# A change to a kernel

A Trainium2 kernel in raw Bass. Each change is traced through the code before it is run; then its result is given, and at the end why.

## The inputs

From the reference program:

~~~python
D_MODEL = 1024
BATCH = 1
SEQ = 512
DEPTH = 1
GRID_W = 64
CTX_LEN = 256
MIX_W = D_MODEL
GDN_W = MIX_W // 2
GDN_DK = 128
GDN_DV = 128
GDN_HEADS = GDN_W // GDN_DV
SSM_W = MIX_W - GDN_W
SSM_HEADDIM = 64
SSM_HEADS = SSM_W // SSM_HEADDIM
SSM_GROUPS = 2
SSM_STATE = 128
SHORT_CONV = 3
CHUNK = 64
D_FF = ((8 * D_MODEL // 3 + 127) // 128) * 128
FFN_CONV = 3
EPS = 1e-6
GDN_SPLITS = (GDN_HEADS * GDN_DK, GDN_HEADS * GDN_DK, GDN_HEADS * GDN_DV, GDN_W, 2 * GDN_HEADS, 2 * GDN_HEADS)
SSM_SPLITS = (SSM_W, SSM_W, SSM_GROUPS * SSM_STATE, SSM_GROUPS * SSM_STATE, 2 * SSM_HEADS)
IN_DIM = sum(GDN_SPLITS) + sum(SSM_SPLITS)
GDN_CONV_CH = 2 * GDN_HEADS * GDN_DK + GDN_HEADS * GDN_DV
SSM_CONV_CH = SSM_W + 2 * SSM_GROUPS * SSM_STATE
DEPTH_2 = 2
Q_BLOCK = 128
N_A = DEPTH_2 // 2
N_B = DEPTH_2 - N_A
ALPHA = (2.0 * DEPTH_2) ** 0.25
BETA = (8.0 * DEPTH_2) ** -0.25
A_HEAD_DIM = 64
A_HEADS = D_MODEL // A_HEAD_DIM
LORA_W = 64
LORA_A = 64
LORA_G = 128
def setup_inputs(seed=0):
    out = dict(first_inputs(seed))
    for name, value in second_inputs(seed + 1).items():
        if name != "x":
            out[name + "_2"] = value
    return out
def setup_inputs(seed=0):
    import zlib
    import numpy as np
    out = dict(_drawn_inputs(seed))
    spreads = {}
    factors = {'ctx': 3.745,
     'c_ctx': 5.155,
     'b_ada': 3.844,
     'norm1_g': 2.746,
     'gdn_norm_g': 6.624,
     'ssm_conv_b': 7.277,
     'ssm_D': 35.432,
     'ssm_norm_g': 4.793,
     'norm2_g': 3.63,
     'ffn_conv_b': 8.0,
     'a_w1_2': 8.0,
     'a_w2_2': 8.0,
     'a_a0_2': 7.003,
     'a_k_k_2': 19.452,
     'a_k_a_2': 5.488,
     'a_lnx_g_2': 5.904,
     'a_lnx_b_2': 8.0,
     'b_subln_g_2': 5.179}
    for name, (base, spread) in spreads.items():
        noise = np.random.default_rng([zlib.crc32(name.encode()), seed]).standard_normal(out[name].shape)
        drawn = base * np.exp(spread * noise) if base else spread * noise
        out[name] = jnp.asarray(drawn.astype(out[name].dtype))
    for name, factor in factors.items():
        out[name] = (out[name] * factor).astype(out[name].dtype)
    return out
~~~

## The kernel

This version passes the check below. Parts that the changes do not touch are left out, as marked.

~~~python
from collections import namedtuple
from contextlib import ExitStack
import numpy as np
import concourse.bass as bass
from concourse import mybir
F32 = mybir.dt.float32
ALU = mybir.AluOpType
ACT = mybir.ActivationFunctionType
AX = mybir.AxisListType
def named(**items):
    return namedtuple("Named", list(items))(**items)
class Program:
# ... lines 13 to 15 left out
P = 128
D = 1024
KD = D // P
SEQ = 512
CTX = 256
TOK = SEQ + CTX
NCX = CTX // P
NC = TOK // P
# ... lines 24 to 36 left out
RING = 3
SLOT = 4096
VECS = [("norm1_g", 8), ("norm2_g", 8), ("final_g", 8), ("b_ada", 48), ("gdn_cw", 36), ("ssm_cw", 24),
# ... lines 40 to 46 left out
    at, out = 0, {}
# ... lines 48 to 53 left out
def const_matrices():
    p, f = np.arange(P)[:, None], np.arange(P)[None, :]
    spread = np.concatenate([np.broadcast_to(p == 32 * q, (P, P)) for q in range(4)], 1)
# ... lines 57 to 66 left out
def bucket_onehot():
# ... lines 68 to 70 left out
                 * np.float32(8)).astype(np.int32)
    b = np.where(rel > 0, 16, 0) + np.where(n < 8, n, np.minimum(large, 15))
# ... lines 73 to 83 stand in the diff
    order += [(part, i) for i in range(4) for part in ("down_a", "down_b")]
    order += [(w, i) for w in ("w_r", "w_k") for i in range(2)] + [("lora", 0)] + [("w_v", i) for i in range(2)]
    order += [("w_o", i) for i in range(2)]
# ... lines 87 to 91 left out
def build(nc, t, out):
    g = Program(nc, t, out)
    with ExitStack() as ctx:
        def sb(name, n):
            return ctx.enter_context(nc.sbuf_tensor(name, [P, n], F32))
        def sem(name):
            return ctx.enter_context(nc.semaphore(name))
        ring = sb("weight_ring", RING * SLOT)
        g.slots = [ring[:, i * SLOT:(i + 1) * SLOT] for i in range(RING)]
# ... lines 101 to 106 stand in the diff
        g.c = named(**{k: consts[:, a:a + n] for k, (a, n) in CONST_AT.items()})
        g.v = named(**{k: vecs[:, a:a + n] for k, (a, n) in VEC_AT.items()})
        g.consts, g.vecs = consts, vecs
        g.landed = [sem(f"weights_landed{i}") for i in range(RING)]
        g.acc_ready = sem("acc_ready")
        g.acc_free = sem("acc_free")
        g.ada_ready = sem("ada_ready")
        g.mod_staged = sem("mod_staged")
        g.mod_turned = sem("mod_turned")
        g.stored = sem("output_stored")
        g.groups = 0
        g.order = weight_order()
        g.release, groups, adas = [], 0, 0
# ... lines 120 to 127 left out
        g.used = 0
        for stage in STAGES:
            stage(g)
def view(g, at, *shape):
    n = int(np.prod(shape))
    v = g.arena[:, at:at + n]
    assert at + n <= 35712, (at, n)
    if len(shape) == 2:
        v = v.rearrange("p (a b) -> p a b", b=shape[1])
    if len(shape) == 3:
        v = v.rearrange("p (a b c) -> p a b c", b=shape[1], c=shape[2])
    return v
def stage_sems(g, ctx, *names):
    g.stage_no += 1
    sems = {n: ctx.enter_context(g.nc.semaphore(f"{n}_{g.stage_no}")) for n in names}
    def clear():
        for x in sems.values():
            g.nc.gpsimd.sem_clear(x)
    ctx.callback(clear)
    return named(**sems)
def stream_weights(g, sp, chunks, ahead=RING):
    end = min(g.used + chunks + ahead, len(g.order))
    for n in range(g.loaded, end):
        if n >= RING:
            sp.wait_ge(*g.release[n - RING])
        name, i = g.order[n]
        src = g.t[name][i]
        sp.dma_start(g.slots[n % RING][:, 0:src.shape[1]], src).then_inc(g.landed[n % RING], 16)
    g.loaded = end
# ... lines 157 to 164 left out
        for off, rhs, width in parts:
# ... lines 166 to 174 left out
def bcast(ap, axis, shape):
    return ap.unsqueeze(axis).to_broadcast(shape)
def group_sums(pe, banks, left, rows):
    for c in range(NC):
        mm = pe.matmul(banks[c // 4][32 * (c % 4):32 * (c % 4) + 32, 0:P], left[0],
                       rows[:, c * P:(c + 1) * P], start=left[1], stop=left[2], skip_group_check=True)
    return mm
# ... lines 182 to 188 stand in the diff
        sq = view(g, 12288, 3, TOK)
# ... lines 190 to 196 stand in the diff
        with nc.Block() as block:
# ... lines 198 to 240 stand in the diff
                act.wait_ge(s.var, 2)
                act.activation(inv[:, 0:P], inv[:, 0:P], ACT.Sqrt).then_inc(s.root, 1)
                act.activation(inv[0:64, P:2 * P], inv[0:64, P:2 * P], ACT.Sqrt).then_inc(s.root, 1)
            @block.vector
            def _(dve):
                dve.memset(cs[:, :, :], 0.0).then_inc(s.padded, 1)
                dve.wait_ge(s.sums, KD)
                parts = (inv[:, 0:P], inv[0:64, P:2 * P])
                for part, sums in zip(parts, (g.banks[0][:, 0:P], g.banks[3][0:64, 0:P])):
                    dve.tensor_scalar(part, sums, 1.0 / D, EPS, ALU.mult, ALU.add).then_inc(s.var, 1)
                for i, part in enumerate(parts):
                    dve.wait_ge(s.root, i + 1)
# ... lines 253 to 277 stand in the diff
    bank = g.banks[7]
    cols = slice((i % 4) * P, (i % 4 + 1) * P)
    for k in range(KD):
        for j in range(4):
# ... lines 282 to 295 stand in the diff
class Chain:
# ... lines 297 to 310 left out
def stage_in_proj(g):
    nc = g.nc
    tiles = []
    for name, n, both, at in (("k", 4, 1, 4), ("v", 4, 1, 8), ("q", 4, 0, 0)):
        tiles += [(name, i, both, g.v.gdn_cw, 12, at + i, None) for i in range(n)]
    for name, n, both, at in (("xs", 4, 1, 0), ("B", 2, 1, 4), ("C", 2, 0, 6)):
# ... lines 317 to 320 left out
    dst = {n: view(g, AT[n], k, w) for n, k, w in (("k", 4, TOK), ("v", 4, TOK), ("q", 4, SEQ), ("xs", 4, TOK),
# ... lines 322 to 328 stand in the diff
    raw = view(g, RAW_AT, NC, 32)
    raw_rows = view(g, 26368, 2, P)
    k, q, v, xs, B = (dst[n] for n in ("k", "q", "v", "xs", "B"))
    tok = [(view(g, AT["v_tok"], NC, 512), v, 4), (view(g, AT["xs_tok"], NC, 512), xs, 4),
           (view(g, AT["B_tok"], NC, 256), B, 2), (view(g, AT["k_tok"], NC, 512), k, 4)]
    jobs = [(*tok[i], c) for i, cs_ in ((0, range(6)), (1, range(4)), (2, range(6)), (3, range(3)), (1, (4, 5)), (3, (3, 4, 5)))
# ... lines 335 to 344 left out
    rows = [(k, sqk, i, NC, 6 * i) for i in range(4)] + [(q, sqq, i, 4, 24 + 4 * i) for i in range(4)]
    bd = [g.c.bd[:, i * P:(i + 1) * P] for i in range(4)]
# ... lines 347 to 352 left out
        first, end, at = batches[b]
        return b, (n - first) % 4, at[:, (n - first) // 4 * P:(n - first) // 4 * P + P]
# ... lines 355 to 386 stand in the diff
                def small_turned():
                    pe.wait_ge(s.rows_out, 2)
                    pe.transpose(g.banks[6][:, 256:384], raw_rows[:, 0, :], g.c.ident)
                    pe.transpose(g.banks[6][:, 384:448], raw_rows[0:64, 1, :], g.c.ident[0:64, 0:64]).then_inc(s.small_ready, 1)
# ... lines 391 to 403 left out
                def turn(j):
                    to, src, n, c = jobs[j]
# ... lines 406 to 417 left out
                def spread(i):
                    src, sq, m, n, at = rows[i]
# ... lines 420 to 422 left out
                    if 1 <= i <= 4:
                        pe.wait_ge(s.unit, i)
                    if i > 4:
                        pe.wait_ge(s.unit, max(4, i - 1))
                    for c in range(n):
                        cols = slice(spread_at(i) + c * P, spread_at(i) + (c + 1) * P)
                        b, j, norm = norm_of(at + c)
                        mm = pe.matmul(g.psum[:, cols], g.c.spread[:, j * P:(j + 1) * P], norm, start=True, stop=True)
                    mm.then_inc(s.spread, 1)
# ... lines 432 to 447 stand in the diff
                    pe.wait_ge(s.unit, 8)
                    for r, h_ in enumerate(halves):
                        pe.matmul(g.banks[5 + r][:, 0:48].rearrange("p (c n) -> p c n", c=NC), g.c.ones[h_, :],
                                  g_decay[h_, :, :], start=True, stop=True).then_inc(s.cum, 1)
# ... lines 452 to 467 stand in the diff
                            norm_sums(1)
# ... lines 469 to 473 left out
                        if (i, m) == (5, 2):
# ... lines 475 to 477 left out
                            spread(2)
                        if (i, m) == (5, 3):
# ... lines 480 to 488 stand in the diff
                            turns(16, 19)
                        if (i, m) == (6, 2):
                            turns(19, 23)
# ... lines 492 to 505 stand in the diff
                        spread(6)
                        spread(7)
                        turns(10, 13)
# ... lines 509 to 514 stand in the diff
                                       scale=gain[:, k_, side:side + 1]).then_inc(s.h_done, 1)
                def silu_of(i):
                    name, m, both = tiles[i][0:3]
                    act.wait_ge(s.conv_done, i + 1)
                    width = TOK if both else SEQ
                    act.activation(dst[name][:, m, :], acc[:, i % 3, 0:width], ACT.Silu).then_inc(s.silu_done, 1)
                def small_rows():
                    act.wait_ge(s.small_rows, 1)
                    act.activation(raw_rows[:, 0, :], g.banks[6][:, 0:P], ACT.Copy).then_inc(s.rows_out, 1)
# ... lines 524 to 537 left out
                def squares(first):
                    for i in range(first, first + 4):
                        src, sq, m, n, at = rows[i]
# ... lines 541 to 546 left out
                def copy_turned(first, end):
                    for j in range(first, end):
                        to, src, n, c = jobs[j]
                        act.wait_ge(s.turned, j + 1)
                        if j == 0:
                            act.wait_ge(s.silu_done, n_conv)
                        if j == 6:
                            act.wait_ge(s.sums, 3)
                        act.activation(to[:, c, :], g.banks[1 + 2 * (j % 2)][:, 0:n * P], ACT.Copy).then_inc(s.copied, 1)
                def gate_exponentials():
# ... lines 557 to 567 stand in the diff
                    if i >= 3:
                        act.wait_ge(s.silu_done, i - 2)
                    for off, lo, width in sides(both):
                        bias = g.v.ssm_cb[:, cb:cb + 1] if cb is not None else 0.0
                        act.activation(acc[:, i % 3, lo:lo + width], g.banks[2 * ((group0 + i) % 3) + off][:, 0:width],
                                       ACT.Identity, bias=bias,
                                       scale=cw[:, step + at:step + at + 1]).then_inc(s.centre, 1)
                    if i >= 1:
# ... lines 576 to 582 stand in the diff
                    if i == 13:
                        squares(0)
# ... lines 585 to 588 left out
                for i in range(n_conv, len(tiles)):
                    name, m = tiles[i][0:2]
                    act.wait_ge(g.acc_ready, group0 + i + 1)
# ... lines 592 to 607 left out
                act.wait_ge(s.cum_exp, 7)
            @block.vector
            def _(dve):
                def small_gates():
                    dve.wait_ge(s.small_out, 1)
                    dve.tensor_tensor(z[:, :, 0:24], raw[:, :, 0:24], bcast(g.v.dt_bias, 1, [P, NC, 24]),
                                      ALU.add).then_inc(s.small_v, 1)
                    dve.tensor_copy(z[:, :, 24:32], raw[:, :, 24:32]).then_inc(s.small_v, 1)
# ... lines 616 to 622 stand in the diff
                    dve.wait_ge(s.small_v, 4)
                    dve.scalar_tensor_tensor(decay[:, :, :], sp_[:, :, 0:24], -1.0, bcast(neg_a, 1, [P, NC, 24]),
# ... lines 625 to 647 left out
                def unit(i):
                    src, sq, m, n, at = rows[i]
                    dve.wait_ge(s.spread, i + 1)
                    dve.tensor_tensor(src[:, m, :], src[:, m, :], g.psum[:, spread_at(i):spread_at(i) + n * P],
                                      ALU.mult).then_inc(s.unit, 1)
                def take_turned(j):
                    to, src, n, c = jobs[j]
                    dve.wait_ge(s.turned, j + 1)
                    if j == 10:
# ... lines 657 to 671 stand in the diff
                        small_gates()
# ... lines 673 to 676 left out
                    dve.wait_ge(s.centre, centres)
                    for tap in (0, 2):
                        for j, (off, lo, width) in enumerate(parts):
# ... lines 680 to 690 left out
                            else:
                                ins.then_inc(s.tap, 1)
                        if tap == 0:
                            dve.wait_ge(s.tap, taps)
                    dve.wait_ge(s.conv_done, i + 1)
                    dve.engine_nop().then_inc(g.acc_free, 1)
                    if i >= 18:
                        take_sums(i - 18)
# ... lines 699 to 723 stand in the diff
def turned_halves(ap, lvl, which):
    m = 1 << lvl
    step, first = (256 + m, 0) if which == 0 else (256 - m, m)
# ... lines 727 to 757 left out
def stage_mixers(g):
# ... lines 759 to 761 left out
    B, C = view(g, AT["B"], 2, TOK), view(g, AT["C"], 2, SEQ)
# ... lines 763 to 771 left out
    t, xs = view(g, 8192, 8, 64), view(g, 8704, 8, 64)
# ... lines 773 to 776 left out
    S = [r0[:, 1024 + 1024 * i:2048 + 1024 * i].rearrange("p (b n) -> p b n", b=8) for i in (0, 1)]
# ... lines 778 to 809 left out
    with ExitStack() as ctx:
# ... lines 811 to 813 left out
        with nc.Block() as block:
            @block.sync
            def _(sp):
                pass
            @block.gpsimd
            def _(pool):
# ... lines 820 to 883 left out
                def decayed_state(i, step):
# ... lines 885 to 887 left out
                    for d, r in sides(step):
                        rows = slice(4 * d, 4 * d + 4)
# ... lines 890 to 1333 left out
        mm = pe.matmul(bank[32 * j:32 * j + 32, 0:P], g.c.ones[:, 0:32], rows[:, i * P:(i + 1) * P],
                       start=first, stop=last, skip_group_check=True)
# ... lines 1336 to 1338 left out
    for _ in range(2):
# ... lines 1340 to 1342 left out
    for _ in range(2):
# ... lines 1344 to 1359 left out
def stage_out_proj(g):
# ... lines 1361 to 1367 left out
    chunk0, group0 = g.used, g.groups
    ks = (4, 5, 6, 7, 0, 1, 2, 3)
    turn_bank = (1, 3, 1, 3, 5, 1, 3, 5)
    with ExitStack() as ctx:
        s = stage_sems(g, ctx, "x_in", "turned", "taken", "sq", "sums", "var", "root", "inv", "spread", "head_sq", "scaled", "mix",
                       "sq2", "power", "gains")
        with nc.Block() as block:
            @block.sync
            def _(sp):
                sp.dma_start(x[:, :, :], g.t["xc"][:, :, CTX:TOK]).then_inc(s.x_in, 16)
                stream_weights(g, sp, 2)
            @block.tensor
            def _(pe):
                def turn(i):
                    src = y_tok if i < 4 else o_tok
# ... lines 1383 to 1432 left out
            def _(act):
                def head_squares(c):
                    for h in range(4):
                        act.activation(junk[:, 4 * c + h, :], o_tok[:, c, h * P:(h + 1) * P], ACT.Square,
                                       accum_out=power_h[:, 4 * c + h:4 * c + h + 1]).then_inc(s.head_sq, 1)
                head_squares(0)
                for i in range(4):
                    act.wait_ge(s.taken, i + 1)
                    if i >= 2:
                        act.wait_ge(s.sums, i - 1)
                    act.activation(sq[:, i % 2, :], gated[:, i, :], ACT.Square).then_inc(s.sq, 1)
                for c in (1, 2, 3):
                    head_squares(c)
                act.wait_ge(s.var, 1)
                act.activation(inv, inv, ACT.Sqrt).then_inc(s.root, 1)
                act.wait_ge(s.var, 2)
                act.activation(inv_h, inv_h, ACT.Sqrt).then_inc(s.root, 1)
                for k in range(KD):
                    act.wait_ge(g.acc_free, group0 + k + 1)
                    if k >= 3:
                        act.wait_ge(s.power, k - 2)
                    act.activation(sq2[:, k % 2, :] if k else power, x[:, k, :], ACT.Square).then_inc(s.sq2, 1)
# ... lines 1455 to 1505 left out
        mm = pe.matmul(bank[:, j * P:(j + 1) * P], g.c.spread[:, j * P:(j + 1) * P], rows, start=True, stop=True)
# ... lines 1507 to 1520 left out
    lo, hi = slice(0, half), slice(half, SEQ)
# ... lines 1522 to 1532 left out
    chunk0, group0 = g.used, g.groups
# ... lines 1534 to 1555 left out
        s = stage_sems(g, ctx, "sums", "side", "side4", "prod", "p1", "took", "centre", "tap", "conv", "silu", "hid", "order",
                       "added", "sq", "power", *RMS_SEMS)
# ... lines 1558 to 1567 left out
            def _(sp):
                stream_weights(g, sp, ALL)
# ... lines 1570 to 1845 left out
R_AT, K_AT, V_AT = 0, 4096, 8192
# ... lines 1847 to 1850 left out
    at = [12288 + 512 * k for k in range(KD)]
    at[4], at[6], at[7] = BONUS_AT + 1024, BONUS_AT + 1536, BONUS_AT + 3072
# ... lines 1853 to 1864 left out
    chunk0, group0 = g.used, g.groups
# ... lines 1866 to 1884 left out
            def _(sp):
                sp.dma_start(lora2, g.t["lora2"]).then_inc(s.lora_in, 16)
                stream_weights(g, sp, 6)
                sp.wait_ge(s.lora_in, 16)
# ... lines 1889 to 2131 left out
    rs, ks, vs = (view(g, at, KD, SEQ) for at in (R_AT, K_AT, V_AT))
# ... lines 2133 to 2145 left out
    t, xs = view(g, 20480, 8, 64), view(g, 20992, 8, 64)
# ... lines 2147 to 2149 left out
    psum = g.psum
# ... lines 2151 to 2159 left out
        both = psum[:, :].rearrange("p (b n) -> p b n", b=8)[:, first:first + step + 1:step, :]
# ... lines 2161 to 2184 left out
            def _(sp):
                stream_weights(g, sp, 0)
# ... lines 2187 to 2630 left out
                def unit(p):
                    y = y_of(p).rearrange("p t d n -> p (t d) n")
                    dve.wait_ge(s.root, p + 1)
                    dve.reciprocal(yvar, yvar).then_inc(s.rinv, 1)
                    dve.wait_ge(s.rinv, p + 1)
                    dve.tensor_tensor(y, y, bcast(yvar, 2, [P, 8, 64]), ALU.mult).then_inc(s.hat, 1)
# ... lines 2637 to 2672 left out
                def scaled(p):
                    dve.wait_ge(s.exp, 4 * p + 4)
                    dve.tensor_tensor(by_chunk(at_)[:, :, 1:64], by_chunk(at_)[:, :, 1:64], by_chunk(e_t)[:, :, 0:63],
                                      ALU.mult).then_inc(s.prep, 1)
                    dve.tensor_tensor(by_chunk(at_)[:, :, 0], by_chunk(at_)[:, :, 0], back, ALU.mult).then_inc(s.prep, 1)
                    dve.tensor_tensor(rs[:, p, :], rs[:, p, :], e_t, ALU.mult).then_inc(s.prep, 1)
                    dve.tensor_tensor(fstep[:, p, 0:7], by_chunk(e_t)[:, 0:7, 63], emid[:, 1:8],
                                      ALU.mult).then_inc(s.f, 1)
# ... lines 2681 to 2795 left out
    mean, square, _ = norm_stats(g)
# ... lines 2797 to 2803 left out
def residual_product(g, src, begun=(), three=(0, 2, 4)):
    nc = g.nc
    x = view(g, X_AT, KD, SEQ)
    sq, shift, first = view(g, SQUARE_AT, 2, SEQ), view(g, SHIFT_AT, SEQ), view(g, FIRST_AT, P)
    total, power = view(g, TOTAL_AT, SEQ), view(g, TOTAL_AT + SEQ, SEQ)
    chunk0, group0 = g.used, g.groups
    quarters = range(4)
    banks = [g.banks[three[m % 3]] for m in range(KD)]
# ... lines 2812 to 2821 left out
            def _(sp):
                stream_weights(g, sp, 2)
# ... lines 2824 to 2852 left out
            def _(act):
                act.wait_ge(s.shift_all, 1)
                act.activation(shift, g.banks[5][:, :], ACT.Copy).then_inc(s.shift, 1)
                for k in range(KD):
                    tile_ready(act, k)
                    if k >= 3:
                        act.wait_ge(s.power, k - 2)
                    act.activation(sq[:, k % 2, :] if k else power, x[:, k, :], ACT.Square).then_inc(s.sq, 1)
# ... lines 2861 to 2902 left out
    mean, _, inv = norm_stats(g)
# ... lines 2904 to 2906 left out
    for _ in range(2):
# ... lines 2908 to 2917 left out
    _, square, inv = norm_stats(g)
# ... lines 2919 to 2942 left out
    lo, hi = slice(0, HALF), slice(HALF, SEQ)
# ... lines 2944 to 2946 left out
    chunk0, group0 = g.used, g.groups
    UP, ALL = 8, 16
    sq = [view(g, at + HALF, HALF) for at in (MLP_V_AT, 35328 - HALF)] + [g.c.lvl[:, SEQ:SEQ + HALF], view(g, MLP_S1_AT, HALF)]
    first = view(g, 35584, P)
# ... lines 2951 to 2980 left out
            def _(sp):
                stream_weights(g, sp, ALL)
# ... lines 2983 to 3275 left out
Q_AT, PROB_AT, REV_AT, O_AT = 0, 12288, 16384, 28160
LAM_AT = 32256
# ... lines 3278 to 3291 left out
    lo, hi = slice(0, HALF), slice(HALF, SEQ)
    side = [view(g, at, 4, HALF) for at in QKV_SIDE_AT]
    p1, u2, v_ = (view(g, QKV_P1_AT + 512 * n, 2, HALF) for n in range(3))
    chunk0, group0 = g.used, g.groups
# ... lines 3296 to 3313 left out
            def _(sp):
                sp.dma_start(onehot[0:32, :], g.t["onehot"]).then_inc(s.tables, 16)
                sp.dma_start(table[0:32, :], g.t["rel_bias"]).then_inc(s.tables, 16)
                sp.wait_ge(s.line_sb, 2)
                sp.dma_start(rel, line[0:NH, :]).then_inc(s.line_out, 16)
                sp.wait_ge(s.line_out, 16)
                sp.dma_start(rev[:, :, :], windows).then_inc(s.rev, 16)
                stream_weights(g, sp, ALL)
                sp.wait_ge(s.rev, 16)
# ... lines 3323 to 3410 left out
            def _(act):
                head_act(g, act, s, 1)
                act.wait_ge(s.line, 1)
                act.activation(line[0:NH, 0:512], g.banks[6][0:NH, :], ACT.Copy).then_inc(s.line_sb, 1)
                act.activation(line[0:NH, 512:640], g.banks[7][0:NH, 0:128], ACT.Copy).then_inc(s.line_sb, 1)
                for c in range(ALL):
                    act.wait_ge(s.prod, 6 * c + 1)
                    if c >= 1:
                        act.wait_ge(s.took, 6 * (c - 1) + 2)
                    act.activation(p1.rearrange("p a n -> p (a n)"), g.banks[0][:, :], ACT.Copy,
                                   scale=1.0 if c < 4 else SCALE).then_inc(s.p1, 1)
                    if c == 1:
                        act.wait_ge(s.lam, 1)
                        act.activation(lam[:, 0:2], lam[:, 0:2], ACT.Exp).then_inc(s.lam_exp, 1)
# ... lines 3425 to 3488 left out
    turned = [view(g, PROB_AT + 3072 + 512 * b, 4, P) for b in (0, 1)]
    junk = view(g, REV_AT + 4096, P)
    lam, gain = view(g, LAM_AT + 3, 1), view(g, LAM_AT + 4, 1)
# ... lines 3492 to 3504 left out
        s = stage_sems(g, ctx, "gain", "chain", "scores", "top", "max", "exp", "attn", "turned", "copied", "values", "sq",
                       "oev", "var", "root", "rinv", "scaled")
        with nc.Block() as block:
            @block.sync
            def _(sp):
                stream_weights(g, sp, 0)
# ... lines 3511 to 3689 left out
            def _(sp):
                for k in range(KD):
                    sp.wait_ge(s.normed, k + 1)
                    sp.dma_start(g.out[:, k, :], x[:, k, :]).then_inc(g.stored, 16)
                sp.wait_ge(g.stored, 16 * KD)
            @block.tensor
            def _(pe):
                head_pe(g, pe, s)
            @block.scalar
            def _(act):
                head_act(g, act, s, 3)
            @block.vector
            def _(dve):
                head_inverse(g, dve, s)
                head_tiles(g, dve, s, 0, KD)
                dve.wait_ge(s.scaled, KD)
# ... lines 3706 to 3727 left out
    w_in = i["w_in"][0]
# ... lines 3729 to 3731 left out
    zs, xs, bc = w_in[:, 2064:2576], w_in[:, 2576:3088], w_in[:, 3088:3600]
# ... lines 3733 to 3743 left out
    vecs = np.concatenate([vec[n] for n, _ in VECS], 1)
# ... lines 3745 to 3751 left out
        xc=fm(np.concatenate([i["ctx"][0], i["x"][0]], 0)), cc=np.ascontiguousarray(cc.reshape(KD, P, 2).transpose(1, 0, 2)),
        vecs=np.ascontiguousarray(vecs), consts=const_matrices(), onehot=bucket_onehot(),
        rel_bias=np.ascontiguousarray(i["rel_bias_2"]),
        w_small=np.ascontiguousarray(w_in[:, small_cols].reshape(KD, P, 32).transpose(1, 0, 2)),
        ada=tiled(i["w_ada"][0], 512), w_in=tiled(np.concatenate([k, v, q, xs, bc, zg, zs], 1), 512),
# ... lines 3757 to 3776 left out
~~~

## The check

Each version is built for the chip and then run in the instruction-level simulator with its race detector on. The run must end, and the outputs must be finite and agree with the reference within bounds. A version can fail by a data race, a semaphore race, a deadlock, NaN or inf, wrong values, a read of memory that it has not written, or a refusal by the build. The simulator fills memory that was never written with NaN and refuses most reads of bytes that still belong to an earlier tile.

## Change 1, to the kernel above

~~~diff
--- before.py
+++ after.py
@@ -73,11 +73,12 @@
     assert (b[rel <= -P] == 15).all()
     rows = np.arange(32)[:, None]
     return np.ascontiguousarray((rows == b[None, :]).astype(np.float32) - (rows == 15))
-ADAS = ((4,), (5,), (6,), (7,), (8, 9), (10, 11), ())
+LATE_ADAS = ((4,), (5,), (6,), (7,), (8,), (9,), (10, 11))
 def weight_order():
-    order = [("ada", i) for i in range(4)]
-    for i, adas in enumerate(ADAS):
-        order.append(("w_in", i))
+    order = [("ada", 0), ("ada", 2), ("w_in", 0), ("ada", 1), ("ada", 3)]
+    for i, adas in enumerate(LATE_ADAS):
+        if i:
+            order.append(("w_in", i))
         order += [("ada", j) for j in adas]
     order += [("w_out", i) for i in range(2)]
     order += [("gate_up", i) for i in range(DFF // 256)]
@@ -101,6 +102,8 @@
         consts = sb("consts_sb", NCONST)
         vecs = sb("vecs_sb", NVEC)
         g.mod = sb("mod", 96)[:, :].rearrange("p (t c) -> p t c", c=2)
+        g.cond = sb("cond", KD)
+        g.mod_staging = sb("mod_staging", 512)
         g.arena = sb("arena", 35712)
         g.psum = ctx.enter_context(nc.psum_tensor("psum", [P, 4096], F32))
         g.banks = [g.psum[:, 512 * i:512 * (i + 1)] for i in range(8)]
@@ -182,7 +185,7 @@
 def stage_norm1(g):
     nc = g.nc
     with ExitStack() as ctx:
-        s = stage_sems(g, ctx, "cond_in", "x_in", "consts_in", "vecs_in", "small_in", "squares", "c_silu", "padded", "sums",
+        s = stage_sems(g, ctx, "cond_in", "x_in", "x_rest", "consts_in", "vecs_in", "small_in", "squares", "c_silu", "padded", "sums",
                        "var", "root", "inv", "spread", "scaled", "mod_sum", "gain")
         xc = view(g, 6144, KD, TOK)
         h = view(g, 0, KD, TOK)
@@ -190,7 +193,7 @@
         inv = view(g, 12288 + 3 * TOK, 2 * P)
         cv = view(g, 12288 + 4 * TOK, KD, 2)
         cs = view(g, CS_AT, KD, 32)
-        staged = view(g, MOD_ROWS_AT, 512)
+        staged = g.mod_staging
         gain = view(g, GAIN_AT, KD, 2)
         small = view(g, SMALL_AT, KD, 32)
         n_chunk = g.used
@@ -198,43 +201,43 @@
             @block.sync
             def _(sp):
                 sp.dma_start(cv[:, :, :], g.t["cc"]).then_inc(s.cond_in, 16)
-                sp.dma_start(xc[:, :, :], g.t["xc"]).then_inc(s.x_in, 16)
-                stream_weights(g, sp, 1, 0)
+                sp.dma_start(xc[:, 0:4, :], g.t["xc"][:, 0:4, :]).then_inc(s.x_in, 16)
                 sp.dma_start(g.consts[:, 0:FIRST_CONSTS], g.t["consts"][:, 0:FIRST_CONSTS]).then_inc(s.consts_in, 16)
+                sp.dma_start(xc[:, 4:8, :], g.t["xc"][:, 4:8, :]).then_inc(s.x_rest, 16)
+                stream_weights(g, sp, 2, 0)
+                sp.dma_start(g.vecs[:, :], g.t["vecs"]).then_inc(s.vecs_in, 16)
                 stream_weights(g, sp, 3, 0)
-                sp.dma_start(g.vecs[:, :], g.t["vecs"]).then_inc(s.vecs_in, 16)
                 sp.dma_start(small[:, :, :], g.t["w_small"]).then_inc(s.small_in, 16)
-                stream_weights(g, sp, 4)
+                stream_weights(g, sp, 5, 0)
                 sp.wait_ge(s.vecs_in, 16)
                 sp.wait_ge(s.small_in, 16)
             @block.tensor
             def _(pe):
-                pe.wait_ge(s.c_silu, 1)
-                mod_chunk(g, pe, n_chunk, 0, cs)
                 pe.wait_ge(s.consts_in, 16)
                 for k in range(KD):
                     pe.wait_ge(s.squares, k + 1)
                     group_sums(pe, (g.banks[0], g.banks[3]), (g.c.ones[:, 0:32], k == 0, k == KD - 1), sq[:, k % 3, :]).then_inc(s.sums, 1)
-                mod_chunk(g, pe, n_chunk + 1, 1, cs)
+                pe.wait_ge(s.c_silu, 2)
+                mod_chunk(g, pe, n_chunk, 0, cs)
                 pe.wait_ge(s.inv, 2)
                 quarter_spread(pe, g, g.banks[1], inv[:, 0:P])
                 for j in (0, 1):
                     mm = pe.matmul(g.banks[2][:, j * P:(j + 1) * P], g.c.spread[0:64, j * P:(j + 1) * P], inv[0:64, P:2 * P],
                                    start=True, stop=True)
                 mm.then_inc(s.spread, 1)
-                mod_chunk(g, pe, n_chunk + 2, 2, cs)
-                for _ in range(2):
-                    pe.matmul(g.banks[5][:, :], g.c.ident, g.c.spread, start=True, stop=True)
-                mod_chunk(g, pe, n_chunk + 3, 3, cs)
+                mod_chunk(g, pe, n_chunk + 1, 2, cs)
                 pe.wait_ge(g.mod_staged, 1)
-                mod_turn(g, pe, staged, 0)
+                mod_turn(g, pe, staged, 0, (0, 2))
             @block.scalar
             def _(act):
                 act.wait_ge(s.cond_in, 16)
                 act.wait_ge(s.padded, 1)
                 act.activation(cs[:, :, 0:2], cv[:, :, :], ACT.Silu).then_inc(s.c_silu, 1)
+                act.activation(g.cond[:, :], cv[:, :, 0], ACT.Silu).then_inc(s.c_silu, 1)
                 act.wait_ge(s.x_in, 16)
                 for k in range(KD):
+                    if k == 4:
+                        act.wait_ge(s.x_rest, 16)
                     if k >= 3:
                         act.wait_ge(s.sums, k - 2)
                     act.activation(sq[:, k % 3, :], xc[:, k, :], ACT.Square).then_inc(s.squares, 1)
@@ -253,25 +256,34 @@
                     dve.reciprocal(part, part).then_inc(s.inv, 1)
                 dve.wait_ge(s.spread, 1)
                 dve.wait_ge(s.x_in, 16)
-                for k in range(KD):
+                dve.wait_ge(s.x_rest, 16)
+                def scaled(k):
                     dve.tensor_tensor(h[:, k, :], xc[:, k, :], g.psum[:, 512:512 + TOK], ALU.mult).then_inc(s.scaled, 1)
-                dve.wait_ge(g.ada_ready, 4)
-                dve.tensor_copy(staged, g.banks[7][:, :]).then_inc(g.mod_staged, 1)
+                for k in range(6):
+                    scaled(k)
+                dve.wait_ge(g.ada_ready, 2)
+                stage_columns(g, dve, 0).then_inc(g.mod_staged, 1)
+                scaled(6)
                 dve.wait_ge(s.vecs_in, 16)
                 dve.wait_ge(g.mod_turned, 1)
-                dve.tensor_tensor(*mod_rows(g, 0), ALU.add).then_inc(s.mod_sum, 1)
+                dve.tensor_tensor(*mod_rows(g, 0, slice(0, 4, 2)), ALU.add).then_inc(s.mod_sum, 1)
                 dve.wait_ge(s.mod_sum, 1)
-                dve.tensor_scalar(gain[:, :, :], g.mod[:, 8:16, :], 1.0, None, ALU.add).then_inc(s.gain, 1)
-                dve.wait_ge(s.gain, 1)
-                dve.tensor_tensor(gain[:, :, :], gain[:, :, :], bcast(g.v.norm1_g, 2, [P, 8, 2]),
-                                  ALU.mult).then_inc(s.gain, 1)
+                first_gain(g, dve, gain, slice(0, 4), s.gain)
+                scaled(7)
                 dve.wait_ge(s.gain, 2)
                 dve.wait_ge(s.scaled, KD)
         g.h = h
-        g.used += 4
+        g.used += 2
+def stage_columns(g, dve, first):
+    both = [ap[:, :].rearrange("p (i t n) -> p i t n", i=2, t=2)[:, :, first, :] for ap in (g.mod_staging, g.banks[7])]
+    return dve.tensor_copy(*both)
+def first_gain(g, dve, gain, ks, done):
+    part = gain[:, ks, :]
+    dve.tensor_scalar(part, g.mod[:, 8 + ks.start:8 + ks.stop, :], 1.0, None, ALU.add).then_inc(done, 1)
+    dve.wait_ge(done, 1)
+    dve.tensor_tensor(part, part, bcast(g.v.norm1_g[:, ks], 2, [P, 4, 2]), ALU.mult).then_inc(done, 1)
 SMALL_AT = 35712 - 256
 CS_AT = SMALL_AT - 32 * KD
-MOD_ROWS_AT = 32512
 GAIN_AT = 33024
 def mod_chunk(g, pe, n, i, cs):
     w = chunk_at(g, pe, n, KD, 512)
@@ -282,14 +294,17 @@
             mm = pe.matmul(bank[32 * j:32 * j + 32, cols], cs[:, k, :], w[:, k, j * P:(j + 1) * P],
                            start=(k == 0), stop=(k == KD - 1), skip_group_check=True)
     mm.then_inc(g.ada_ready, 1)
-def mod_turn(g, pe, staged, part):
-    for i in range(4):
-        mm = pe.transpose(g.banks[6][:, i * P:(i + 1) * P], staged[:, i * P:(i + 1) * P], g.c.ident)
+def mod_bank(g, part):
+    return g.banks[7 if part == 2 else 6]
+def mod_turn(g, pe, staged, part, blocks=range(4)):
+    for i in blocks:
+        mm = pe.transpose(mod_bank(g, part)[:, i * P:(i + 1) * P], staged[:, i * P:(i + 1) * P], g.c.ident)
     mm.then_inc(g.mod_turned, 1)
-def mod_rows(g, part):
-    out = g.mod[:, 16 * part:16 * part + 16, :].rearrange("p (i j) c -> p i j c", j=4)
-    turned = g.banks[6][:, :].rearrange("p (i j r) -> p i j r", i=4, j=4)[:, :, :, 0:2]
-    bias = bcast(g.v.b_ada[:, 16 * part:16 * part + 16].rearrange("p (i j) -> p i j", j=4), 3, [P, 4, 4, 2])
+def mod_rows(g, part, blocks=slice(0, 4)):
+    n = len(range(4)[blocks])
+    out = g.mod[:, 16 * part:16 * part + 16, :].rearrange("p (i j) c -> p i j c", j=4)[:, blocks]
+    turned = mod_bank(g, part)[:, :].rearrange("p (i j r) -> p i j r", i=4, j=4)[:, blocks, :, 0:2]
+    bias = bcast(g.v.b_ada[:, 16 * part:16 * part + 16].rearrange("p (i j) -> p i j", j=4)[:, blocks], 3, [P, n, 4, 2])
     return out, turned, bias
 AT = dict(v=6144, xs=9216, k=12288, q=15360, zg=17408, zs=19456, B=21504, C=23040,
           v_tok=24064, k_tok=27136, xs_tok=30208, B_tok=33280)
@@ -322,7 +337,7 @@
                                                   ("B", 2, TOK), ("C", 2, SEQ), ("zg", 4, SEQ), ("zs", 4, SEQ))}
     h = view(g, 0, KD, TOK)
     cs = view(g, CS_AT, KD, 32)
-    staged = view(g, MOD_ROWS_AT, 512)
+    staged = g.mod_staging
     gain = view(g, GAIN_AT, KD, 2)
     small = view(g, SMALL_AT, KD, 32)
     acc = view(g, 24064, 3, TOK)
@@ -355,32 +370,72 @@
     def spread_at(i):
         return 5 * 512 if i < 4 else (5 + i % 2) * 512
     with ExitStack() as ctx:
-        s = stage_sems(g, ctx, "consts_late", "h_done", "small_rows", "rows_out", "small_ready", "small_out", "centre", "tap", "conv_done",
+        s = stage_sems(g, ctx, "consts_late", "mod_sum", "gain", "weighed", "h_done", "small_rows", "rows_out", "small_ready", "small_out", "centre", "tap", "conv_done",
                        "silu_done", "mod_done", "sq", "sums", "var", "root", "inv", "spread", "unit", "turned", "copied",
                        "taken", "small_v", "small_a", "gates", "cum", "cum_exp", "tails")
         chunk0, group0 = g.used, g.groups
+        def w_in_at(i):
+            return chunk0 + (2 + 2 * i if i else 0)
+        def late_ada(j):
+            return chunk0 + (16 if j == 11 else 2 * j - 5)
         with nc.Block() as block:
             @block.sync
             def _(sp):
+                stream_weights(g, sp, 5, 0)
                 sp.dma_start(g.consts[:, FIRST_CONSTS:NCONST], g.t["consts"][:, FIRST_CONSTS:NCONST]).then_inc(s.consts_late, 16)
-                stream_weights(g, sp, 15, 1)
+                stream_weights(g, sp, 17, 1)
                 sp.wait_ge(s.consts_late, 16)
+            @block.gpsimd
+            def _(pool):
+                for j in range(4, 12):
+                    c, done = late_ada(j), 10 * (j - 4)
+                    w = g.slots[c % RING][:, :].rearrange("p (k n) -> p k n", k=KD)
+                    pool.wait_ge(g.landed[c % RING], 16 * (c // RING + 1))
+                    for k_ in range(KD):
+                        pool.tensor_scalar(w[:, k_, :], w[:, k_, :], g.cond[:, k_:k_ + 1], None, ALU.mult).then_inc(s.weighed, 1)
+                    pool.wait_ge(s.weighed, done + 8)
+                    pool.tensor_tensor(w[:, 0:4, :], w[:, 0:4, :], w[:, 4:8, :], ALU.add).then_inc(s.weighed, 1)
+                    pool.wait_ge(s.weighed, done + 9)
+                    pool.tensor_tensor(w[:, 0:2, :], w[:, 0:2, :], w[:, 2:4, :], ALU.add).then_inc(s.weighed, 1)
             @block.tensor
             def _(pe):
+                def first_products(w):
+                    for k_ in range(KD):
+                        pe.wait_ge(s.h_done, 2 * (k_ + 1))
+                        for i in range(3):
+                            for off, lo, width in ((0, CTX, SEQ), (1, 0, CTX)):
+                                mm = pe.matmul(g.banks[2 * ((group0 + i) % 3) + off][:, 0:width], w[:, k_, i * P:(i + 1) * P],
+                                               h[:, k_, lo:lo + width], start=(k_ == 0), stop=(k_ == KD - 1))
+                            if k_ == KD - 1:
+                                mm.then_inc(g.acc_ready, 1)
+                        if k_ == 1:
+                            mod_chunk(g, pe, chunk0 + 1, 1, cs)
+                        if k_ == 2:
+                            mod_chunk(g, pe, chunk0 + 2, 3, cs)
+                            pe.wait_ge(g.mod_staged, 2)
+                            mod_turn(g, pe, staged, 0, (1, 3))
+                def late_sums(j):
+                    if j == 8:
+                        pe.wait_ge(g.mod_staged, 3)
+                    pe.wait_ge(s.weighed, 10 * (j - 3))
+                    w = g.slots[late_ada(j) % RING][:, 0:1024].rearrange("p (k n) -> p k n", k=2)
+                    cols = slice((j % 4) * P, (j % 4 + 1) * P)
+                    for k_ in (0, 1):
+                        for q_ in range(4):
+                            mm = pe.matmul(g.banks[7][32 * q_:32 * q_ + 32, cols], g.c.ones[:, 0:32], w[:, k_, q_ * P:(q_ + 1) * P],
+                                           start=(k_ == 0), stop=(k_ == 1), skip_group_check=True)
+                    mm.then_inc(g.ada_ready, 1)
                 def product(n, w, i):
                     group = group0 + i
                     if i >= 3:
                         pe.wait_ge(g.acc_free, group - 2)
                     for off, lo, width in ((0, CTX, SEQ), (1, 0, CTX))[:1 + tiles[i][2]]:
                         for k_ in range(KD):
-                            if i == 0 and off == 0:
-                                if k_ == 0:
-                                    pe.matmul(g.banks[5][:, :], g.c.ident, g.c.spread, start=True, stop=True)
-                                pe.wait_ge(s.h_done, 2 * (k_ + 1))
                             mm = pe.matmul(g.banks[2 * (group % 3) + off][:, 0:width], w[:, k_, (i % 4) * P:(i % 4 + 1) * P],
                                            h[:, k_, lo:lo + width], start=(k_ == 0), stop=(k_ == KD - 1))
                     mm.then_inc(g.acc_ready, 1)
                 def small_products():
+                    pe.wait_ge(s.mod_sum, 1)
                     for k_ in range(KD):
                         mm = group_sums(pe, (g.banks[6], g.banks[7]), (small[:, k_, :], k_ == 0, k_ == KD - 1), h[:, k_, :])
                     mm.then_inc(s.small_rows, 1)
@@ -432,16 +487,16 @@
                 def gate_sums():
                     pe.wait_ge(s.consts_late, 16)
                     pe.wait_ge(s.gates, 3)
-                    pe.wait_ge(g.mod_staged, 3)
+                    pe.wait_ge(s.unit, 8)
                     for part, tris in enumerate(((g.c.le, g.c.ge), (g.c.gt, g.c.lt), (g.c.ones, g.c.ones))):
                         for d in (0, 1):
                             at = 64 + 96 * part + 48 * d
-                            pe.matmul(g.banks[7][:, at:at + 48].rearrange("p (c n) -> p c n", c=NC), tris[d],
+                            pe.matmul(g.banks[6][:, at:at + 48].rearrange("p (c n) -> p c n", c=NC), tris[d],
                                       decay[:, :, 12 * d + 4:12 * d + 12], start=True, stop=True)
                     for part in (0, 1):
                         for d in (0, 1):
                             at = 352 + 48 * part + 24 * d
-                            mm = pe.matmul(g.banks[7][:, at:at + 24].rearrange("p (c n) -> p c n", c=NC), bd[2 * part + d],
+                            mm = pe.matmul(g.banks[6][:, at:at + 24].rearrange("p (c n) -> p c n", c=NC), bd[2 * part + d],
                                            g_decay[:, :, 4 * d:4 * d + 4], start=True, stop=True)
                     mm.then_inc(s.cum, 1)
                 def gate_totals():
@@ -452,16 +507,18 @@
                 def turns(first, end):
                     for j in range(first, end):
                         turn(j)
-                n = chunk0
                 for i in range(7):
+                    n = w_in_at(i)
                     w = chunk_at(g, pe, n, KD, 512)
-                    n += 1
-                    for m in range(4):
+                    if i == 0:
+                        first_products(w)
+                        small_products()
+                    for m in range(0 if i else 3, 4):
                         product(n, w, 4 * i + m)
-                        if (i, m) == (0, 1):
-                            small_products()
-                        if (i, m) == (0, 2):
+                        if i == 0:
                             small_turned()
+                        elif m == 1:
+                            late_sums(3 + i)
                         if (i, m) == (4, 2):
                             norm_sums(0)
                         if (i, m) == (4, 3):
@@ -480,9 +537,7 @@
                             spread(3)
                             spread(4)
                         if (i, m) == (6, 0):
-                            pe.wait_ge(g.mod_staged, 3)
                             pe.wait_ge(s.unit, 8)
-                            mod_turn(g, pe, staged, 2)
                             turns(13, 16)
                         if (i, m) == (6, 1):
                             gate_sums()
@@ -492,14 +547,14 @@
                         if (i, m) == (6, 3):
                             gate_totals()
                             turns(23, len(jobs))
-                    for j in ADAS[i]:
-                        if j == 8:
-                            pe.wait_ge(s.small_out, 1)
-                            pe.wait_ge(g.mod_staged, 2)
-                            mod_turn(g, pe, staged, 1)
-                        mod_chunk(g, pe, n, j, cs)
-                        n += 1
+                            late_sums(10)
+                            late_sums(11)
+                            pe.wait_ge(g.mod_staged, 4)
+                            mod_turn(g, pe, staged, 2)
                     if i == 4:
+                        pe.wait_ge(s.small_out, 1)
+                        pe.wait_ge(g.mod_staged, 3)
+                        mod_turn(g, pe, staged, 1)
                         norm_sums(2)
                     if i == 5:
                         spread(5)
@@ -509,6 +564,8 @@
             @block.scalar
             def _(act):
                 for k_ in range(KD):
+                    if k_ == 4:
+                        act.wait_ge(s.gain, 2)
                     for side, lo, hi in ((1, 0, CTX), (0, CTX, TOK)):
                         act.activation(h[:, k_, lo:hi], h[:, k_, lo:hi], ACT.Identity,
                                        bias=g.mod[:, k_, side:side + 1],
@@ -557,11 +614,11 @@
                     act.wait_ge(s.cum, 1)
                     for out, at in ((e_cum, 64), (dte, 160), (e_tot, 256)):
                         act.activation(out.rearrange("p c (d n) -> p d c n", d=2),
-                                       g.banks[7][:, at:at + 96].rearrange("p (d c n) -> p d c n", d=2, c=NC),
+                                       g.banks[6][:, at:at + 96].rearrange("p (d c n) -> p d c n", d=2, c=NC),
                                        ACT.Exp).then_inc(s.cum_exp, 1)
                     for out, at in ((g_cum, 352), (g_tail, 400)):
                         act.activation(out.rearrange("p c (d n) -> p d c n", d=2),
-                                       g.banks[7][:, at:at + 48].rearrange("p (d c n) -> p d c n", d=2, c=NC),
+                                       g.banks[6][:, at:at + 48].rearrange("p (d c n) -> p d c n", d=2, c=NC),
                                        ACT.Exp).then_inc(s.cum_exp, 1)
                 for i, (name, m, both, cw, step, at, cb) in enumerate(tiles[:n_conv]):
                     act.wait_ge(g.acc_ready, group0 + i + 1)
@@ -576,7 +633,7 @@
                         silu_of(i - 1)
                     if i == 1:
                         small_rows()
-                    if i == 2:
+                    if i == 3:
                         small_tokens()
                     if i == 5:
                         softplus()
@@ -616,7 +673,7 @@
                     dve.wait_ge(s.small_v, 2)
                     dve.tensor_scalar(pos[:, :, 0:24], z[:, :, 0:24], 0.0, None, ALU.max).then_inc(s.small_v, 1)
                 def decays():
-                    dve.wait_ge(g.ada_ready, 12)
+                    dve.wait_ge(g.ada_ready, 4)
                     dve.wait_ge(s.small_a, 4)
                     dve.wait_ge(s.small_v, 3)
                     dve.tensor_tensor(sp_[:, :, 0:24], sp_[:, :, 0:24], pos[:, :, 0:24], ALU.add).then_inc(s.small_v, 1)
@@ -657,15 +714,19 @@
                         dve.wait_ge(s.spread, 8)
                         dve.wait_ge(s.small_v, 8)
                         dve.wait_ge(s.gates, 3)
-                    if src is xs:
-                        dve.wait_ge(g.mod_turned, 3)
                     dve.tensor_copy(to[:, c, :], g.banks[1 + 2 * (j % 2)][:, 0:n * P]).then_inc(s.taken, 1)
                 def stage_modulation(done):
                     dve.wait_ge(g.ada_ready, done)
-                    dve.tensor_copy(staged, g.banks[7][:, :]).then_inc(g.mod_staged, 1)
+                    dve.tensor_copy(staged[:, :], g.banks[7][:, :]).then_inc(g.mod_staged, 1)
                 def add_modulation(part):
-                    dve.wait_ge(g.mod_turned, part + 1)
+                    dve.wait_ge(g.mod_turned, part + 2)
                     dve.tensor_tensor(*mod_rows(g, part), ALU.add).then_inc(s.mod_done, 1)
+                dve.wait_ge(g.ada_ready, 4)
+                stage_columns(g, dve, 1).then_inc(g.mod_staged, 1)
+                dve.wait_ge(g.mod_turned, 2)
+                dve.tensor_tensor(*mod_rows(g, 0, slice(1, 4, 2)), ALU.add).then_inc(s.mod_sum, 1)
+                dve.wait_ge(s.mod_sum, 1)
+                first_gain(g, dve, gain, slice(4, 8), s.gain)
                 centres = taps = 0
                 for i, (name, m, both, cw, step, at, cb) in enumerate(tiles[:n_conv]):
                     if i == 4:
@@ -699,25 +760,21 @@
                 take_sums(2)
                 add_modulation(1)
                 inverse_norms()
-                for i in range(5):
-                    unit(i)
-                stage_modulation(12)
-                for i in range(5, len(rows)):
+                for i in range(len(rows)):
                     unit(i)
                 decays()
-                for j in range(10, 13):
+                for j in range(10, len(jobs)):
                     take_turned(j)
-                add_modulation(2)
-                for j in range(13, len(jobs)):
-                    take_turned(j)
+                stage_modulation(12)
                 dve.wait_ge(s.cum_exp, 5)
                 dve.wait_ge(s.small_v, 8)
                 dve.tensor_tensor(dte[:, :, :], dte[:, :, :], dt[:, :, :], ALU.mult).then_inc(s.tails, 1)
                 dve.tensor_tensor(g_tail[:, :, :], g_tail[:, :, :], g_beta[:, :, :], ALU.mult).then_inc(s.tails, 1)
                 dve.wait_ge(s.tails, 2)
+                add_modulation(2)
                 dve.wait_ge(s.taken, len(jobs) - 10)
                 dve.wait_ge(s.mod_done, 2)
-        g.used += 15
+        g.used += 17
         g.groups += 28
 def half_blocks(ap, lvl, which):
     return ap.rearrange("p (x t m) -> p x t m", t=2, m=1 << lvl)[:, :, which, :]
~~~

### Trace

1. Hunks in order.
- `weight_order`: new order ada0, ada2, w_in0, ada1, ada3, ada4, w_in1, ada5, and so on; ring slots, `g.landed`, `g.release`.
- `build`: new SBUF tensors `g.cond` (8 fp32) and `g.mod_staging` (512 fp32).
- `stage_norm1`: new semaphore `x_rest`; `staged` moves out of the arena; the `xc` load is split; two `mod_chunk` calls (0, 2) in bank 7; `c_silu` counts to 2; staging and gain cover half; `g.used += 2`.
- New `stage_columns`, `first_gain`, `mod_bank`; `mod_turn` and `mod_rows` take blocks; part 2 turns into bank 7.
- `stage_in_proj`: semaphores `mod_sum`, `gain`, `weighed`; a new GpSimd block scales ring slots in place; `first_products`, `late_sums`; a dummy matmul into bank 5 goes.
- `gate_sums` and `gate_exponentials` move from bank 7 to bank 6; the wait becomes `s.unit` 8.
- ScalarE: wait on `s.gain` at `k_ == 4`; `small_tokens` at i == 3.
- VectorE: `decays` waits `ada_ready` 4; a `mod_turned` wait goes; a new prologue; `stage_modulation(12)` and `add_modulation(2)` move to the end; `g.used += 17`.

2. Chunk indices. Order: 0 ada0, 1 ada2, 2 w_in0, 3 ada1, 4 ada3, 5 ada4, 6 w_in1, 7 ada5, 8 w_in2, 10 w_in3, 12 w_in4, 13 ada8, 14 w_in5, 15 ada9, 16 w_in6, 17 ada10, 18 ada11. With `chunk0 = 2`: `w_in_at` gives 2, 6, 8, ..., 16; `late_ada(4)` = 5, `late_ada(10)` = 17, `late_ada(11)` = 18. All match, and 2 + 17 = 19 equals the old 4 + 15.

3. SBUF space. Added: (8 + 512) × 4 = 2080 bytes per partition. Ring and arena take (12288 + 35712) × 4 = 192000 bytes, `mod` 384. `NCONST` and `NVEC` are left out, so the total cannot be formed.

4. Ring release. Lines 120 to 127, which build `g.release`, are left out and unchanged. The counters named beside them are `groups` and `adas`. TensorE raises `ada_ready` in order ada0, ada2, ada1, ada3, ada4...ada11, which is chunk order. Could the stream stall? Chunk 5 needs chunk 2 released (four `acc_ready`, including `product` m = 3). These need chunks 3 and 4, loaded in `stage_norm1` after `ada_ready` 1 and 2. `late_sums(4)` at (1,1) releases chunk 5 for chunk 8, needed at i = 2. Chunk 18 needs chunk 15, released by `late_sums(9)` at (6,1). Chunk 19 needs `acc_ready` of (6,3). No cycle forms.

5. GpSimd block. Operands are SBUF fp32 only. `g.cond` is written by `act.activation(g.cond[:, :], cv[:, :, 0], ACT.Silu)` one stage earlier, and `pe.wait_ge(s.c_silu, 2)` observes it. For j = 4: c = 5, slot 2, wait `landed[2] >= 32`; for j = 11: c = 18, slot 0, wait 112. Counts per j: 8 + 1 + 1 = 10, with waits at `done + 8` and `done + 9` between dependent instructions. `late_sums(j)` waits 10(j − 3): 10 for j = 4, 80 for j = 11. The slot is refilled only after TensorE's `ada_ready`, which follows all GpSimd writes.

6. Values of the late sums. The ones-matmul sums over partitions the two partial rows, writing the same total to all 32 rows of each quadrant. After the turn, both columns r = 0, 1 carry the `cv[:, :, 0]` modulation. The ScalarE loop maps side 0 to `CTX:TOK`, the sequence tokens. Whether later stages read side 1 of parts 1 and 2 lies in left-out lines. Each group opens with `start=(k_ == 0)` per quadrant and closes before the next opens, so accumulation stays sound.

7. `stage_norm1`, bank 7. `stage_columns(g, dve, 0)` views 512 as (2, 2, 128) and copies blocks 0 and 2, the ones written, after `ada_ready >= 2`. `mod_turn(..., (0, 2))` follows `mod_staged >= 1`; `mod_rows(g, 0, slice(0, 4, 2))` gives n = 2 and writes `mod` rows 0-3 and 8-11. `first_gain` with `slice(0, 4)` reads rows 8-11 behind `mod_sum`. `scaled(6)` reads banks 1-2 while TensorE writes bank 6. Only written bytes are read here.

8. Start of `stage_in_proj`. TensorE: `h_done` 2 and 4, `mod_chunk` 1, `h_done` 6, `mod_chunk` 3 (`ada_ready` = 4), wait `mod_staged` 2, turn (1, 3), `mod_turned` = 2. VectorE stages, adds, raises `mod_sum`, then `s.gain` reaches 2, releasing ScalarE at `k_ == 4`. The chain resolves. Open groups sit in banks 0-5, apart from 6 and 7. `small_products` overwrites banks 6 and 7 behind `pe.wait_ge(s.mod_sum, 1)`, which follows VectorE's reads of both.

9. Bank 7 after `small_products`. `group_sums` puts c = 4, 5 into bank 7, partitions 0:64, columns 0:128; ScalarE's `small_rows` copies them. `late_sums(4)` at (1,1) writes bank 7 columns 0:128. Is it ordered? `small_turned` at (0,3) has `pe.wait_ge(s.rows_out, 2)` before it on TensorE. That closes it. `small_turned` itself cannot stall: `small_rows` runs at ScalarE i == 1, needing only tiles 0 and 1, and `small_tokens` at i == 3 follows product 3.

10. Part 1. `late_sums(7)` at (4,1) gives `ada_ready` = 8. `late_sums(8)` at (5,1) waits `mod_staged` 3, which needs a `stage_modulation(8)` inside the VectorE loop, lines 673 to 676, left out. The old code waited for that same staging after i == 4, as the new `mod_turn` does. The earlier reader of `staged`, turn (1, 3), precedes `ada_ready` 8 on TensorE; the Trainium skill's "TensorE: Matmul & The Clock Gate" states matmuls complete in program order. `add_modulation(1)` waits `mod_turned` 3, the right count.

11. `gate_sums` in bank 6, columns 64:448. Earlier VectorE users: `add_modulation(1)` reads bank 6, and `unit(i)` for i ≥ 4 reads `spread_at` bank 5 or 6 (i = 5, 7). `pe.wait_ge(s.unit, 8)` covers all units directly. `add_modulation(1)` raises `mod_done` and precedes the units on VectorE. For i < 4, spreads span banks 5-6 and their extra waits (420 to 422) are left out and unchanged. `gate_totals` then writes bank 6 columns 0:48; its first wait lines are partly left out. Previously ScalarE read bank 7 while `gate_totals` wrote 5 and 6; now ScalarE's `gate_exponentials` reads bank 6 columns 64:448 after `s.cum >= 1`.

12. Following that. The printed body of `gate_totals` is `pe.wait_ge(s.unit, 8)` then `pe.matmul(g.banks[5 + r][:, 0:48]...)`; the diff context shows `def gate_totals():` directly before it, so nothing is hidden. There is no wait on `s.cum_exp`. For r = 1, TensorE writes bank 6 while ScalarE's five exponentials may be reading it. Between `gate_sums` at (6,1) and `gate_totals` at (6,3) lie products 26 and 27 and `turns`. Product waits are on `acc_free` of groups 23 and 24; turns 16-22 are taken by VectorE, whose `cum_exp` wait comes after all `take_turned`. Where ScalarE calls `gate_exponentials` is left out. The bytes are disjoint (0:48 against 64:448), but the Trainium skill's "PSUM — Partial Sum Buffer" states that different columns of one bank and quadrant still collide. `halves` is left out; the output spans all 128 partitions. No printed line orders the pair; a call position before ScalarE frees group 24 is the only route, and it would need `cum` first, which (6,1) supplies.

13. Part 2. `late_sums(10)`, `(11)` give 12; VectorE stages after all `take_turned`; the turn into bank 7 waits `mod_staged` 4; `add_modulation(2)` waits `mod_turned` 4 and reads bank 7. `decays` needs nothing late. The removed `mod_turned` wait guarded `staged` inside `xs_tok`, an alias now gone.

14. Weighing. Counts, indices, first reads and waits close. The one open finding is step 12: a TensorE write to bank 6 with no printed order against ScalarE's reads of it, introduced by the bank move. Space and side-1 use stay unverified but show no fault. The forecast is a PSUM bank conflict reported as a data race, with a real chance that left-out waits close it.

Verdict before the run: it fails with a data race (chance of passing: 42 in 100).

### Result

The version failed with a data race.

~~~text
PsumBankConflict: PSUM bank conflict (core 0): PE WRITE(psum) and the earlier Activation READ(psum) both use PSUM bank 6, partitions 0-31, and nothing orders them: the earlier instruction is Activation instruction #122 and engine PE is only synchronized with Activation instructions through #116.
Prior Instruction I-1452 : ACT Activation out=[dt.float32@arena_set+35488:[[35712, 128], [4, 2], [8, 6], [1, 4]]] in=[dt.float32@psum_set+3472:[[4096, 128], [1, 48]], 0, 1, 0] func=ActivationFunctionType.Exp  update:S[cum_exp_2]++1
Current Instruction I-1213 :  PE Matmult out=[dt.float32@psum_set+3072:[[4096, 128], [1, 48]]] in=[dt.float32@arena_set+2320912:[[35712, 64], [1, 48]], dt.float32@consts_sb_set+233600:[[3648, 64], [1, 128]]] start_tensor_calc=True stop_tensor_calc=True tile_size=(64, 128) tile_position=(64, 0)  update:S[cum_2]++1
~~~

## Trying a fix

Step 12 found this. PSUM offset 3472 is bank 6 column 400, the `g_tail` exponential (Activation #122; PE is synchronized only through #116); 3072 is `gate_totals` at `r = 1`. Before its first matmul, TensorE must wait for the five `s.cum_exp` increments.

~~~diff
--- before.py
+++ after.py
@@ -501,4 +501,5 @@
                     mm.then_inc(s.cum, 1)
                 def gate_totals():
+                    pe.wait_ge(s.cum_exp, 5)
                     pe.wait_ge(s.unit, 8)
                     for r, h_ in enumerate(halves):
~~~

Five exponentials raise `s.cum_exp` to 5, so the wait covers every bank 6 read at columns 64:448. Increments 6 and 7 likely follow the totals, hence this wait. The message calls the fifth exponential earlier than the first write to bank 6, so it needs nothing behind the wait, and a deadlock is unlikely. The remaining risk is a later fault in the closing turns, part 2, or a following stage whose lines are left out. Chance of passing: 82 in 100.

The patched version passed the check.

The run confirms that the added wait orders the pair; the patched version was not run on a chip. The patch cures the fault and keeps the move to bank 6. "Before its first matmul" asks too much: the `r = 0` matmul writes bank 5, so only `r = 1` needs the wait, and the overlap of `r = 0` with the exponentials is given up. The try's "the first write to bank 6" is wrong: `gate_sums` writes that bank before the exponentials read it, and the message names the write of `gate_totals` at `r = 1`. That the five need nothing behind the new wait follows from the printed `act.wait_ge(s.cum, 1)`, their only wait in `gate_exponentials`. Where ScalarE calls them is left out, so only the run showed that no deadlock follows. The order of increments 6 and 7 was a guess at left-out lines.

## Why change 1 failed

The rule comes from the Trainium skill's "PSUM — Partial Sum Buffer": two engines that access one bank and quadrant at the same time collide, even at disjoint columns. Before the change the exponentials read bank 7, which `gate_totals` does not write, so that pair needed no wait. On a chip (not run), an overlap in time would, by that page, raise `PSUM_COLLISION` and mostly give the reader wrong data.

The trace in hindsight. The forecast was right, and step 12 decided it.

Step 11 is false in "its first wait lines are partly left out": `gate_totals` is printed whole, as step 12 corrected. Step 4's loads of chunks 3 and 4 in `stage_norm1` follow from the printed `stream_weights(g, sp, 5, 0)`; only the waits it gives them, `ada_ready` 1 and 2, rested on the left-out `g.release`. Steps 3, 6, 10, 11 and 12 also rested on left-out lines.

The message settles step 12's doubt: no hidden wait ordered the pair. The patched version passes in the simulator, so the space, release and side-1 doubts produced no fault in that check.

To carry over. When a change moves PSUM data to another bank, list every other engine's access to that bank over the data's lifetime, at any column. Any two accesses to one bank and quadrant by different engines need an order, by a wait where nothing else gives it, so that the later one starts after the earlier one has completed.
